# A change to a kernel

A Trainium2 kernel in raw Bass. Each change is traced through the code before it is run; then its result is given, and at the end why.

## The inputs

From the reference program:

~~~python
D_MODEL = 1024
BATCH = 1
SEQ = 128
DEPTH = 2
DEC_BATCH = 1
DEC_SEQ = 512
PAST_LEN = 256
GRID_W = 64
N_EVEN = (DEPTH + 1) // 2
N_ODD = DEPTH // 2
MIX_W = D_MODEL
HALF_W = MIX_W // 2
H_A = 4
DV_A = HALF_W // H_A
DK_A = DV_A // 2
GATE_RANK = 16
GLA_TAU = 16.0
GLA_CHUNK = 64
HD_B = 128
H_B = HALF_W // HD_B
KV_B = H_B // 2
HY_W = HALF_W
FILT_EMB = 33
FILT_BANDS = (FILT_EMB - 1) // 2
FILT_HID = 64
HY_MIN_DECAY = math.log(1e-2) / 1.5
HY_MAX_DECAY = math.log(1e-2) / 0.3
H_D = 4
V_D = HALF_W // H_D
NOPE_D = V_D
ROPE_D = NOPE_D // 2
Q_RANK = D_MODEL // 4
KV_RANK = D_MODEL // 8
FFN_H = -(-8 * D_MODEL // (3 * 256)) * 256
ROPE_THETA = 10000.0
Q_BLOCK = 128
EPS = 1e-6
EVEN_SIZES = [H_A * DK_A, H_A * DK_A, H_A * DV_A, H_A * DV_A, GATE_RANK, GATE_RANK, H_B * HD_B, KV_B * HD_B, KV_B * HD_B]
EVEN_SPLITS = [int(s) for s in np.cumsum(EVEN_SIZES)[:-1]]
IN_EVEN = sum(EVEN_SIZES)
ODD_SIZES = [3 * HY_W, Q_RANK, KV_RANK, ROPE_D]
IN_ODD = sum(ODD_SIZES)
~~~

The reference program's inputs, by name, type and shape:

~~~text
x_prompt: float32 [1, 128, 1024]
x_sample: float32 [1, 512, 1024]
state_gla_fwd: float32 [1, 1, 4, 64, 128]
state_gla_bwd: float32 [1, 1, 4, 64, 128]
cache_gqa_k: float32 [1, 1, 256, 2, 128]
cache_gqa_v: float32 [1, 1, 256, 2, 128]
cache_mla_ckv: float32 [1, 1, 256, 128]
cache_mla_kpe: float32 [1, 1, 256, 64]
c: float32 [1, 1024]
c_ctx: float32 [1024]
w_mod: float32 [2, 1024, 6144]
b_mod: float32 [2, 6144]
w_in_even: float32 [1, 1024, 2592]
w_gla_gate_f: float32 [1, 16, 256]
b_gla_gate_f: float32 [1, 256]
w_gla_gate_b: float32 [1, 16, 256]
b_gla_gate_b: float32 [1, 256]
g_gla_norm: float32 [1, 128]
g_gqa_q: float32 [1, 128]
g_gqa_k: float32 [1, 128]
w_out_even: float32 [1, 1024, 1024]
w_in_odd: float32 [1, 1024, 1984]
w_hy_conv: float32 [1, 3, 1536]
b_hy_conv: float32 [1, 1536]
hy_skip: float32 [1, 512]
w_filt1: float32 [1, 33, 64]
b_filt1: float32 [1, 64]
filt_freq: float32 [1, 64]
w_filt2: float32 [1, 64, 64]
b_filt2: float32 [1, 64]
w_filt3: float32 [1, 64, 1024]
g_mla_q: float32 [1, 256]
w_mla_qb: float32 [1, 256, 768]
g_mla_kv: float32 [1, 128]
w_mla_kvb: float32 [1, 128, 1024]
w_out_odd: float32 [1, 1024, 1024]
w_ffn_in: float32 [2, 1024, 5632]
w_ffn_out: float32 [2, 2816, 1024]
g_final: float32 [1024]
~~~

## The kernel

This version passes the check below. Parts that the changes do not touch are left out, as marked.

~~~python
from contextlib import ExitStack
import math
import numpy as np
import concourse.bass as bass
from concourse import mybir
F32 = mybir.dt.float32
F32R = mybir.dt.float32r
I8 = mybir.dt.int8
ACT = mybir.ActivationFunctionType
ALU = mybir.AluOpType
AX = mybir.AxisListType
P = 128
D = 1024
KD = D // P
LS, LP = 512, 128
T = LS + LP
# ... lines 17 to 20 left out
PAST = 256
NKEY = PAST + T
H_A, DK, DV = 4, 64, 128
# ... lines 24 to 102 left out
def build_program(nc, i_, o_):
    ctx = ExitStack()
    with ctx:
        def sem(name):
            return ctx.enter_context(nc.semaphore(name))
# ... lines 108 to 121 left out
        ident = sb("ident", [P, P])
# ... lines 123 to 153 left out
        ta = area(phase_at, phase_end)
# ... lines 155 to 161 left out
        ta = area(phase_at, phase_end)
# ... lines 163 to 165 left out
        ta = area(phase_at + 12 * 4 * HY, phase_end)
        dft = ta("dft", [P, LS // P, 2 * LS])
        dftp = ta("dftp", [P, 2 * LP])
        hsum = ta("hsum", [P, TT, HY])
        ta = area(sb_at["whi0"], sb_at["modw0"] - TT * HY * 4)
# ... lines 171 to 183 left out
        ta = area(phase_at, phase_end)
# ... lines 185 to 194 left out
        ta = area(work_at, phase_at)
# ... lines 196 to 211 left out
        ta = area(sb_at["qs"], phase_at)
        rope = ta("rope", [P, 2, LS])
        kcache = ta("kcache", [P, PAST // P, KV_B * HD])
        kout = ta("kout", [P, KV_B, HD])
        nsq = ta("nsq", [P, 2, T])
        rot = ta("rot", [P, 2, LS])
        nrs = ta("nrs", [P, 6, T])
# ... lines 219 to 226 stand in the diff
        ainv = ta("ainv", [P, 20])
        gcos = sb("gcos", [P, 4, HY], at=sb_at["modw0"])
        gsin = sb("gsin", [P, 4, HY], at=sb_at["modw1"])
# ... lines 230 to 233 left out
        ta = area(hh_at, sb_at["ident"])
# ... lines 235 to 237 left out
        ta = area(b_end, phase_end // 32 * 32 - 8192)
        ckv = ta("ckv", [P, NKEY])
        kpz = ta("kpz", [P, 2, NKEY])
        cachec = ta("cachec", [P, PAST // P, P])
        cachep = ta("cachep", [P, PAST // P, 2, ROPE])
# ... lines 243 to 245 left out
        ta = area(work_at, sb_at["modw0"])
# ... lines 247 to 250 left out
        idftp = ta("idftp", [P, 2, LP])
        ta = area(hh_at, sb_at["cq"])
# ... lines 253 to 256 left out
        dftp2 = sb("dftp2", [P, 2 * LP], at=phase_at + 16384)
        ta = area(work_at, prob_at)
# ... lines 259 to 264 left out
        ua = ctx.enter_context(nc.psum_tensor("ua", [P, 3, 512], F32))
        ub = ctx.enter_context(nc.psum_tensor("ub", [P, 3, 512], F32))
        pm = ctx.enter_context(nc.psum_tensor("pm", [P, 512], F32))
        pt = ctx.enter_context(nc.psum_tensor("pt", [P, 512], F32))
        sets = [ua, ub]
        banks = [ua[:, 0], ua[:, 1], ua[:, 2], ub[:, 0], ub[:, 1], ub[:, 2], pm[:, :], pt[:, :]]
# ... lines 271 to 281 left out
        ssq_added = sem("square_added")
# ... lines 283 to 338 left out
        kv_t = sem("new_keys_transposed")
        kv_c = sem("new_keys_copied")
        out_st = sem("outputs_stored")
# ... lines 342 to 352 stand in the diff
        g_pre = sem("gate_scaled")
        g_act = sem("gate_activated")
        hid_f = sem("hidden_ready")
# ... lines 356 to 409 left out
        N_FFN_U = sum(GROUPS) + KD * len(GROUPS)
        U_ODD = U_FFN0 + N_FFN_U
        U_OUT1 = U_ODD + 8
# ... lines 413 to 422 stand in the diff
                body(0, False)
                first = 1
            with eng.Fori(first, n // 2 - 1) as i:
# ... lines 426 to 430 left out
        def modcol(layer, tile, v):
            return mod[:, layer, tile, v:v + 1]
# ... lines 433 to 441 left out
        def _(sp):
# ... lines 443 to 455 left out
            sp.dma_start(ident[:, :], i_["c_ident"]).then_inc(s_vec, 16)
# ... lines 457 to 473 left out
            def mod_load(layer, m, s, wait=True):
                if wait:
                    sp.wait_ge(m_mm, 24 * layer + m - 1)
                src = i_["w_mod"][layer, :, bass.ds(m * 256, 256)].rearrange("(k p) n -> p k n", p=P)
# ... lines 478 to 505 left out
            sp.dma_start(vg[:, 0:PAST // P, :], i_["cache_gqa_v"][0, 0].rearrange("(t p) g c -> p t (g c)", p=P)
# ... lines 507 to 528 left out
            def ffn_loads(layer, u0, with_mod):
                t0 = 0
                for gn in GROUPS:
                    def body(i, last):
                        for j in range(2):
                            gate, up = (i_["w_ffn_in"][layer, :, bass.ds(h * FFN + t0 * P + i * 256 + j * P, P)]
# ... lines 535 to 538 left out
                            if with_mod:
                                mod_load(1, t0 + 2 * i + j + 2, j)
                    pairs(sp, gn, body)
                    u0 += gn
# ... lines 543 to 549 stand in the diff
            sp.wait_ge(m_mm, 2 * NMOD)
            sp.dma_start(gcos[:, :, :], spilled[:, 0:4]).then_inc(g_in, 16)
            sp.dma_start(gsin[:, :, :], spilled[:, 4:8]).then_inc(g_in, 16)
            sp.dma_start(gnyq[:, :], spilled[:, 8]).then_inc(g_in, 16)
# ... lines 554 to 578 left out
                sp.dma_start(wqb[:, k, 512:768].rearrange("p (h c) -> p h c", h=H_D), heads[:, :, P:P + ROPE]
                             ).then_inc(l_w, 16)
            sp.dma_start(wkvb[:, :], i_["w_mla_kvb"][0]).then_inc(l_w, 16)
            sp.dma_start(rope2[:, :, :], i_["c_rope"][:, 2:4]).then_inc(l_w, 16)
# ... lines 583 to 589 stand in the diff
                sp.wait_ge(fin_c, KD)
                dst = o_[1][0, t * P:(t + 1) * P] if t < LS // P else o_[0][0]
                sp.dma_start(dst, yout[:, t, :]).then_inc(out_st, 16)
# ... lines 593 to 644 left out
        def _(pe):
            pe.wait_ge(s_vec, 16 * 18)
            pe.transpose(pt[:, 0:P], vrow[:, :], ident[:, :])
            pe.transpose(pt[:, P:2 * P], brow[:, :], ident[:, :]).then_inc(vec_t, 1)
            def filter_layer(n):
# ... lines 650 to 655 left out
                pe.matmul(pm[0:64, 0:LS], w[:, :], src[:, 0:LS], start=True, stop=True)
                pe.matmul(pt[0:64, 0:LP], w[:, :], src[:, LS:T], start=True, stop=True).then_inc(f_mm, 1)
# ... lines 658 to 664 left out
            def filter_spectrum(n):
# ... lines 666 to 675 left out
                elif n == 9:
                    ins = pe.matmul(b, dftp[:, 0:LP], hsum[:, 4], start=True, stop=True)
                elif n == 10:
                    ins = pe.matmul(b, dftp[:, LP:2 * LP], hdif[:, 4], start=True, stop=True)
                else:
                    ins = pe.matmul(b[0:1], dftp[:, LP:LP + 1], hsum[:, 4], start=True, stop=True)
                ins.then_inc(g_mm, 1)
            filter_layer(0)
            for k in range(KD):
# ... lines 685 to 688 left out
                for t in range(TT):
# ... lines 690 to 692 left out
                    ins = pe.transpose(dst, xin[:, t, k * P:(k + 1) * P], ident[:, :])
# ... lines 694 to 711 left out
            def norm_sum(q):
                pe.wait_ge(ssq_added, KD * (q + 1))
                pe.matmul(pm[:, 0:T1], ones[:, :], ssq[:, 0:T1], start=True, stop=True)
                pe.matmul(pt[:, 0:T2], ones[:, :], ssq[:, T1:T], start=True, stop=True).then_inc(ssq_sum, 1)
# ... lines 716 to 741 left out
            def unit(u, s, kt, n, xh, xl, ready=None, turned=False, middle=None, lead=0):
# ... lines 743 to 747 left out
                if turned:
                    for t in range(TT):
# ... lines 750 to 752 left out
                        tok = slice(t * P, (t + 1) * P)
# ... lines 754 to 766 left out
            def gate_mult(n):
# ... lines 768 to 774 left out
                pe.matmul(pm[:, 0:T1], wgate[:, d, g * P:(g + 1) * P], zz[:, 0:T1], start=True, stop=True)
                pe.matmul(pt[:, 0:T2], wgate[:, d, g * P:(g + 1) * P], zz[:, T1:T], start=True, stop=True
# ... lines 777 to 802 left out
            for r in range(NPASS):
# ... lines 804 to 809 left out
                for m, (c0, c1) in enumerate(PAIRS):
# ... lines 811 to 813 left out
                    for c in range(c0, c1):
                        tok = slice(c * P, (c + 1) * P)
                        for g in range(HP):
                            col = (2 * (c - c0) + g) * P
                            for a in range(2):
                                rows = slice(64 * a, 64 * a + 64)
                                ins = pe.matmul(banks[2 * (n % 4) + a][:, col:col + P], keys[rows, g, tok],
                                                queries[rows, g, tok], start=True, stop=True)
# ... lines 822 to 824 left out
            for d in range(2):
                pe.wait_ge(st_q, 2 * d + 2)
                for c in range(TT):
                    if n >= 8:
                        pe.wait_ge(ks_c, n - 7)
                    for g in range(HP):
                        ins = pe.transpose(banks[n % 8][:, g * P:(g + 1) * P],
                                           dd[:, d, g, c * P:(c + 1) * P], ident[:, :])
# ... lines 833 to 859 left out
            for g in range(KV_B):
                for t in range(PAST // P):
                    ins = pe.transpose(ub[:, 2, (2 * g + t) * P:(2 * g + t + 1) * P], kcache[:, t, g * HD:(g + 1) * HD],
                                       ident[:, :])
            ins.then_inc(qk_t, 1)
            for n in range(6):
# ... lines 866 to 870 left out
                pe.matmul(pm[:, 0:T1], ones[:, :], nsq[:, n % 2, 0:T1], start=True, stop=True)
                pe.matmul(pt[:, 0:T2], ones[:, :], nsq[:, n % 2, T1:T], start=True, stop=True).then_inc(n_ss, 1)
            pe.wait_ge(n_ok, 6)
            pe.wait_ge(qk_c, 1)
            for g in range(KV_B):
                ins = pe.transpose(pt[:, g * P:(g + 1) * P], kg[:, g, PAST + LS:NKEY], ident[:, :])
            ins.then_inc(kv_t, 1)
            pe.wait_ge(s_const, 16)
            for n in range(6):
# ... lines 880 to 886 stand in the diff
                        pe.wait_ge(at_e, J + n - 1)
                    out = sets[n % 2][:, 0:2, :].rearrange("p b c -> p (b c)")
                    runs = ((0, 512), (512, PAST + LS)) if b < 4 else ((PAST + LS, NKEY),)
                    for k0, k1 in runs:
                        o0 = k0 if b < 4 else 0
                        parts = list(zip(q_of(h, slice(b * P, (b + 1) * P)), k_of(h, slice(k0, k1))))
                        for m, (q, k) in enumerate(parts):
                            ins = pe.matmul(out[:, o0:o0 + k1 - k0], q, k, start=m == 0, stop=m == len(parts) - 1)
# ... lines 895 to 901 stand in the diff
                    for t in range(6 if b < 4 else 1):
                        dst = ua[:, 2, t * P:(t + 1) * P] if t < 4 else ub[:, 2, (t - 4) * P:(t - 3) * P]
                        ins = pe.transpose(dst, prob[:, n % 2, t * P:(t + 1) * P], ident[:, :])
# ... lines 905 to 931 stand in the diff
            attention(0, lambda h, t: [qg[:, h, t]], lambda h, t: [kg[:, h // 2, t]],
                      lambda h, t: vg[:, t, (h // 2) * HD:(h // 2 + 1) * HD])
            def ring_unit(u, hf, s, kt, n, xh, xl, ready=None, halves=False, lead=0, middle=None):
# ... lines 935 to 958 left out
            def ffn_units(layer, q, u0, with_mod, h_in, hidden):
# ... lines 960 to 965 left out
                for gn in GROUPS:
# ... lines 967 to 982 left out
                    out_units(u0, gn, *hidden, (hid_lo, NF * layer + t0))
# ... lines 984 to 993 left out
            for t in range(TT):
                pe.wait_ge(gv_ok, 4)
                c0 = t * P if t < 4 else LS + 1
                for c in range(4):
                    ins = pe.transpose(banks[t][:, c * P:(c + 1) * P], gv[:, c, c0:c0 + P], ident[:, :])
# ... lines 999 to 1012 left out
            for c in range(4):
                ch = slice(c * P, (c + 1) * P)
# ... lines 1015 to 1017 left out
                for m in range(2):
                    ins = pe.matmul(banks[2 * c + 1][:, 0:LP], specp[:, m, ch], idftp[:, m], start=m == 0, stop=m == 1)
# ... lines 1020 to 1023 left out
            for t in range(PAST // P):
                pe.transpose(pm[:, t * P:(t + 1) * P], cachec[:, t], ident[:, :])
                ins = pe.transpose(pm[:, (2 + t) * P:(3 + t) * P], cachep[:, t].rearrange("p a c -> p (a c)"), ident[:, :])
            ins.then_inc(l_t, 1)
            pe.wait_ge(l_sq, 2)
            for a, (t0, t1) in enumerate(((0, T1), (T1, T))):
                for m in range(2):
                    ins = pe.matmul(ua[:, a, 0:t1 - t0], ones[:, :], sq[:, m, t0:t1], start=m == 0, stop=m == 1)
# ... lines 1032 to 1037 left out
            pe.matmul(pt[:, 0:LS], perm[:, 1, :], kp[:, 0:LS], start=True, stop=True).then_inc(l_sw, 1)
# ... lines 1039 to 1041 left out
            pe.transpose(pm[:, P:2 * P], kp[:, LS:T], ident[:, :]).then_inc(l_ot, 1)
# ... lines 1043 to 1067 left out
            for g in range(2):
                pe.matmul((pm, pt)[g][:, 0:LS], perm[:, 1, :], qp[:, g, 0:LS], start=True, stop=True).then_inc(l_sw, 1)
# ... lines 1070 to 1084 left out
        def _(act):
            n_step = [0]
            def after(ins):
                n_step[0] += 1
                ins.then_inc(act_step, 1)
                act.wait_ge(act_step, n_step[0])
# ... lines 1091 to 1102 left out
            def square(q, n):
                if KD * q + n >= 2:
                    act.wait_ge(ssq_added, KD * q + n - 1)
                act.activation(sq[:, n % 2], x[:, n], ACT.Square, scale=D ** -0.5).then_inc(sq_ready, 1)
# ... lines 1107 to 1112 left out
            def norm_scale(q):
                act.wait_ge(ssq_sum, q + 1)
                inv_sqrt(rstd[:, 0], ((slice(0, T1), pm[:, 0:T1]), (slice(T1, T), pt[:, 0:T2]))).then_inc(rs_ready, 1)
            norm_scale(0)
            for t in range(TT):
                if t >= 2:
                    act.wait_ge(f_fr, t - 1)
                act.activation(fdec[:, t % 2], delta[:, :], ACT.Exp, scale=negt[:, t:t + 1]).then_inc(f_dec, 1)
# ... lines 1121 to 1133 left out
            def norm():
                for k in range(KD):
                    act.wait_ge(hmod, k + 1)
                    act.activation(hhi[:, k], hbuf[:, k % 4], ACT.Copy).then_inc(h_hi, 1)
# ... lines 1138 to 1140 left out
            def w_high(u, s, width):
# ... lines 1142 to 1144 left out
                act.activation(whi[s][:, 0:width], raw[s][:, 0:width], ACT.Copy).then_inc(w_hi, 1)
            w_high(0, 0, KD * EVEN_COLS[0][1])
            norm()
            def copy_out(u, s, tiles, dst, func=ACT.Copy, scale=1.0):
                act.wait_ge(unit_done, u + 1)
                act.activation(dst[:, :, 0:T1], sets[s][:, 0:tiles, 0:T1], func, scale=scale)
                act.activation(dst[:, :, T1:T], sets[s][:, 2, 0:tiles * T2].rearrange("p (j t) -> p j t", j=tiles),
                               func, scale=scale).then_inc(unit_free[s], 1)
            for n, (c0, w) in enumerate(EVEN_COLS):
# ... lines 1154 to 1156 left out
                if n == MOD_AT:
                    act.wait_ge(gate_x, 4)
                    flat = lambda t: t[:, :, :, :].rearrange("p a g t -> p (a g t)")
                    after(act.activation(flat(lgb), flat(lga), ACT.Abs))
                    after(act.activation(flat(lgb), flat(lgb), ACT.Exp, scale=-1.0))
                    act.activation(flat(lgb), flat(lgb), ACT.Ln, bias=1.0).then_inc(gate_l, 1)
                if n == Z_U:
                    act.wait_ge(unit_done, n + 1)
                    act.activation(zz[:, 0:T1], sets[s][0:32, 0, 0:T1], ACT.Copy)
                    act.activation(zz[:, T1:T], sets[s][0:32, 2, 0:T2], ACT.Copy).then_inc(unit_free[s], 1)
                elif n == QA_U:
                    act.wait_ge(g_out, 16)
                    copy_out(n, s, 2, qa, scale=DK ** -0.5)
                elif n == KA_U:
                    copy_out(n, s, 2, ka)
                elif n in (VA_U, VA_U + 1, VG_U):
                    act.wait_ge(unit_done, n + 1)
                    dst = vg[:, PAST // P:, :] if n == VG_U else va[:, :, (n - VA_U) * 256:(n - VA_U) * 256 + 256]
                    act.activation(dst, sets[s][:, :, :].rearrange("p b c -> p (b c)")[:, 0:TT * 256]
                                   .rearrange("p (t c) -> p t c", t=TT), ACT.Copy).then_inc(unit_free[s], 1)
# ... lines 1177 to 1180 left out
                elif n == KG_U:
                    copy_out(n, s, 2, kg[:, :, PAST:NKEY])
            def level_exp(r):
                act.wait_ge(lvl_d, r + 1)
                q_, k_ = lvl_q[r % 3], lvl_k[r % 3]
                ins = act.activation(q_, q_, ACT.Exp, scale=1.0 / TAU)
                if LEVELS[r] > 1:
                    ins = act.activation(k_, k_, ACT.Exp, scale=-1.0 / TAU)
# ... lines 1189 to 1191 left out
            act.activation(q2[:, :, :], qa[:, :, :], ACT.Copy, scale=2.0).then_inc(q2_ok, 1)
            for m, (c0, c1) in enumerate(PAIRS):
                act.wait_ge(sc_mm, m + 1)
                for a in range(2):
                    src = banks[2 * m + a].rearrange("p (c t) -> p c t", t=P)
                    for e in range(2):
                        rows, cols = slice(64 * e, 64 * e + 64), slice(64 - 64 * e, 128 - 64 * e)
                        ins = act.activation(sct_heads[rows, a, 2 * c0:2 * c1, cols], src[rows, 0:2 * (c1 - c0), cols],
                                             ACT.Copy)
# ... lines 1201 to 1204 left out
            for d in range(2):
                act.wait_ge(st_d, d + 1)
                edge = cum[:, d].rearrange("p g (c t) -> p g c t", t=P)[:, :, :, P - 1 if d == 0 else 0]
                act.activation(ebl[:, d], edge, ACT.Exp, scale=1.0 / TAU)
                act.activation(dd[:, d], dd[:, d], ACT.Exp, scale=-1.0 / TAU)
                act.activation(qs[:, d], cum[:, d], ACT.Exp, scale=1.0 / TAU).then_inc(st_e, 1)
# ... lines 1211 to 1213 left out
            for c in range(TT):
# ... lines 1215 to 1217 left out
                act.activation(mf[:, (c % 2) * 512:(c % 2) * 512 + 512], banks[c], ACT.Square,
                               scale=DV ** -0.5).then_inc(o_sq, 1)
# ... lines 1220 to 1222 left out
            for c in range(TT):
                r_ = df[:, c * 512:c * 512 + 512]
                act.activation(r_, r_, ACT.Exp, scale=-0.5).then_inc(o_iv, 1)
            def head_norms(base, n_tiles, src):
                for n in range(n_tiles + 1):
                    if n < n_tiles:
                        if n >= 2:
                            act.wait_ge(n_ss, base + n - 1)
                        act.activation(nsq[:, n % 2], src(n), ACT.Square, scale=HD ** -0.5).then_inc(n_sq, 1)
                    if n >= 1:
                        m = n - 1
                        act.wait_ge(n_ss, base + m + 1)
                        act.activation(nrs[:, m, 0:T1], pm[:, 0:T1], ACT.Ln, bias=epst[:, :])
                        act.activation(nrs[:, m, T1:T], pt[:, 0:T2], ACT.Ln, bias=epst[:, :]).then_inc(n_ln, 1)
                act.wait_ge(n_ln, n_tiles)
                for m in range(n_tiles):
                    act.activation(nrs[:, m], nrs[:, m], ACT.Exp, scale=-0.5).then_inc(n_iv, 1)
            act.wait_ge(o_mm, TT)
            head_norms(0, 6, lambda n: qg[:, n] if n < H_B else kg[:, n - H_B, PAST:NKEY])
# ... lines 1242 to 1248 stand in the diff
                        width = PAST + LS if b < 4 else LP
                        act.wait_ge(at_nm, J + n + 1)
                        if n >= 2:
                            act.wait_ge(at_t, J + n - 1)
                        act.activation(prob[:, n % 2, 0:width],
                                       sets[n % 2][:, 0:2, :].rearrange("p b c -> p (b c)")[:, 0:width], ACT.Exp,
                                       bias=anmax[:, n:n + 1], scale=scale, accum_out=asum[:, n:n + 1]).then_inc(at_e, 1)
# ... lines 1256 to 1273 stand in the diff
                act.wait_ge(w_raw[s], 16 * hf + 16)
                if up is not None:
                    act.wait_ge(w_up[s], 16 * up)
                act.wait_ge(unit_done, u - 1)
                act.activation(whi[s][:, 0:width], raw[s][:, 0:width], ACT.Copy).then_inc(w_hi, 1)
            def after_next(u0, i, j, width, last, nxt, up=None):
                if last:
                    if nxt is None:
                        return
                    width, up = nxt
                ring_high(u0 + 2 * i + j + 2, (u0 + j) // 2 + i + 1, (u0 + j) % 2, width, up)
            def scaled_high(dst, n, j):
                d = dst[:, bass.ds(n, 1), :].rearrange("p a t -> p (a t)")
                x_ = x[:, bass.ds(n, 1), :].rearrange("p a t -> p (a t)")
                act.activation(d[:, 0:2], nextmod[:, j, 1], ACT.Copy)
                for v, (a, b) in enumerate(((0, LS), (LS, T))):
                    ins = act.activation(d[:, 2 + a:2 + b], x_[:, a:b], ACT.Copy, scale=nextmod[:, j, 0, v:v + 1])
                ins.then_inc(h_hi, 1)
            def out_stage(u0, width, nxt, q=None, h_out=None):
                def body(i, last):
                    for j in range(2):
# ... lines 1295 to 1304 stand in the diff
                x_count[0] += KD
            x_count = [0]
            def ffn_stage(layer, q, u0, nxt, hidden, h_out):
                t0 = 0
                for gn in GROUPS:
                    def body(i, last):
                        for j in range(2):
                            after_next(u0, i, j, 2048, last, (gn * P, None), (NF * layer + t0) // 2 + i + 2)
# ... lines 1313 to 1315 left out
                            act.wait_ge(g_pre, NF * layer + t0 + 2 * i + j + 1)
# ... lines 1317 to 1320 left out
                            act.wait_ge(hid_f, NF * layer + t0 + 2 * i + j + 1)
                            act.activation(hidden[:, bass.ds(2 * i + j, 1), :].rearrange("p a t -> p (a t)"), hidf[:, j],
                                           ACT.Copy).then_inc(hid_hi, 1)
# ... lines 1324 to 1326 left out
                    out_stage(u0, gn * P, nxt if end else (2048, (NF * layer + t0 + gn) // 2 + 1), q + 1 if end else None,
# ... lines 1328 to 1334 left out
            def middle_taps(g, units):
# ... lines 1336 to 1338 left out
                for n in range(4 * g, 4 * g + 4):
# ... lines 1340 to 1342 left out
                    act.activation((x1c, gv, x0c)[g][:, m % 4, 0:CW], uh[:, m, 1:1 + CW], ACT.Identity, bias=b,
                                   scale=w).then_inc(c_mid, 1)
            for n in range(8):
# ... lines 1346 to 1355 left out
                for j in range(2):
                    for v, (a, b) in enumerate(((0, LS), (LS, T))):
# ... lines 1358 to 1361 left out
                        else:
                            t = ckv[:, PAST + a:PAST + b] if j == 0 else kp[:, a:b]
# ... lines 1364 to 1367 left out
            for t in range(TT):
                act.wait_ge(gv_t, t + 1)
                act.wait_ge(c_ok, 12)
                act.activation(gvt[:, t], banks[t], ACT.Copy).then_inc(gv_c, 1)
            for n in range(10):
                act.wait_ge(u_mm, n + 1)
                dst = spec[:, n] if n < 8 else specp[:, n - 8]
                act.activation(dst, banks[n % 8], ACT.Copy).then_inc(u_ev, 1)
            for n in range(8):
                c, b = n // 2, n % 2
                act.wait_ge(y_f, n + 1)
                tok = slice(0, LS) if b == 0 else slice(LS, T)
                act.activation(hhi_b[:, c, tok], tmp[:, n % 2, 0:tok.stop - tok.start], ACT.Copy).then_inc(y_hi, 1)
            act.wait_ge(y_lo, 8)
            for m in range(2):
                act.activation(sq[:, m], cq[:, m], ACT.Square, scale=(2 * P) ** -0.5).then_inc(l_sq, 1)
            act.wait_ge(l_ss, 1)
            act.activation(sq[:, 0], ckv[:, PAST:NKEY], ACT.Square, scale=P ** -0.5).then_inc(l_sq, 1)
            for n in range(2):
                act.wait_ge(l_ss, n + 1)
                inv_sqrt(tmp[:, n], ((slice(0, T1), sets[n][:, 0, 0:T1]),
                                     (slice(T1, T), sets[n][:, 1, 0:T2]))).then_inc(l_rs, 1)
            act.wait_ge(l_ot, 1)
            act.activation(ckout[:, :], pm[:, 0:P + ROPE], ACT.Copy).then_inc(l_oc, 1)
            for n in range(17):
                act.wait_ge(l_mm, n + 1)
                s = sets[n % 2]
                if n < 6:
                    dst = qn[:, n] if n < 4 else qp[:, n - 4]
                    act.activation(dst[:, 0:T1], s[:, 0, 0:T1], ACT.Copy)
                    ins = act.activation(dst[:, T1:T], s[:, 1, 0:T2], ACT.Copy)
                elif n < 10:
                    ins = act.activation(kn[:, n - 6], s[:, 0:2, :].rearrange("p b c -> p (b c)")[:, 0:NKEY], ACT.Copy)
                else:
                    ins = act.activation(vm[:, n - 10], s[:, 0, :], ACT.Copy)
# ... lines 1403 to 1409 left out
            inv_sqrt(rstd[:, 0], ((slice(0, T1), pm[:, 0:T1]), (slice(T1, T), pt[:, 0:T2]))).then_inc(rs_ready, 1)
# ... lines 1411 to 1418 left out
        def _(dve):
            n_step = [0]
            def after(ins):
                n_step[0] += 1
                ins.then_inc(dve_step, 1)
                dve.wait_ge(dve_step, n_step[0])
            dve.wait_ge(vec_t, 1)
            dve.tensor_copy(vecs[:, :], pt[:, 0:NVEC]).then_inc(vec_c, 1)
            dve.tensor_copy(bmod[:, :], pt[:, P:P + 96]).then_inc(vec_c, 1)
            def add_square(q, n):
                dve.wait_ge(sq_ready, KD * q + n + 1)
                if n == 0:
                    dve.tensor_copy(ssq[:, :], sq[:, 0]).then_inc(ssq_added, 1)
                else:
                    dve.wait_ge(ssq_added, KD * q + n)
                    dve.tensor_tensor(ssq[:, :], ssq[:, :], sq[:, n % 2], ALU.add).then_inc(ssq_added, 1)
# ... lines 1435 to 1459 left out
            def mod_row(n):
# ... lines 1461 to 1463 left out
                dve.tensor_copy(modrow[:, :], pm[:, 0:256]).then_inc(m_row, 1)
# ... lines 1465 to 1487 left out
            def mod_finish(layer, m0, m1):
                dve.wait_ge(m_red, NMOD * layer + m1)
                tiles = slice(2 * m0, 2 * m1)
# ... lines 1491 to 1522 left out
            def gate_copy(n):
# ... lines 1524 to 1527 left out
                dve.tensor_scalar(lga[:, d, g, T1:T], pt[:, 0:T2], b, None, ALU.add).then_inc(gate_x, 1)
# ... lines 1529 to 1538 left out
            def decays_back():
                tiles = lambda t: t.rearrange("p g (c t) -> p (g c) t", t=P)
# ... lines 1541 to 1601 left out
            for n, (d, c) in enumerate(order):
# ... lines 1603 to 1615 left out
                after(dve.tensor_tensor(pair(st[:, d, nxt]), pair(st[:, d, c]),
                                        ebl[:, d, :, c:c + 1].to_broadcast([P, HP, 2 * DV]), ALU.mult))
                for a in range(2):
                    rows = slice(64 * a, 64 * a + 64)
# ... lines 1620 to 1624 left out
            for c in range(TT):
                tok = slice(c * P, (c + 1) * P)
# ... lines 1627 to 1629 left out
                after(dve.tensor_tensor(w_, banks[c], r_, ALU.mult))
                g = vecs[:, VEC["g_gla_norm"]:VEC["g_gla_norm"] + 1]
                after(dve.scalar_tensor_tensor(heads(w_), heads(w_), g, ra[:, :, tok], ALU.mult, ALU.mult))
                if c == 0:
                    dve.wait_ge(o_mm, TT)
                after(dve.tensor_copy(hhi[:, 0:4, tok], heads(w_)))
                dve.tensor_tensor(hlo[:, 0:4, tok], heads(w_), hhi[:, 0:4, tok].bitcast(F32),
                                  ALU.subtract).then_inc(o_fr, 1)
            dve.wait_ge(qk_t, 1)
            dve.tensor_copy(kg[:, :, 0:PAST], ub[:, 2, :].rearrange("p (g t) -> p g t", g=KV_B)).then_inc(qk_c, 1)
# ... lines 1640 to 1643 left out
            def gqa_apply(n):
                t = qg[:, n] if n < H_B else kg[:, n - H_B, PAST:NKEY]
# ... lines 1646 to 1648 left out
            def rotate(base, n, t, cs, sn, swapped):
# ... lines 1650 to 1653 left out
                after(dve.tensor_tensor(t, t, cs, ALU.mult))
                dve.tensor_tensor(t, t, rot[:, n % 2, :], ALU.add).then_inc(r_ok, 1)
            dve.wait_ge(kv_c, 1)
            for n in range(6):
# ... lines 1658 to 1664 stand in the diff
                    after(dve.tensor_reduce(amax[:, n:n + 1],
                                            sets[n % 2][:, 0:2, :].rearrange("p b c -> p (b c)")[:, 0:width],
# ... lines 1667 to 1701 stand in the diff
                if last:
                    if nxt is None:
                        return
                    width = nxt
                w_rest(u0 + 2 * i + j + 2, (u0 + j) % 2, width)
# ... lines 1707 to 1709 left out
            def next_mod(layer, half, n, j):
                for e, at in enumerate((SCALE, SHIFT)):
                    dve.tensor_copy(nextmod[:, j, e], one(mod[:, layer, bass.ds(24 * half + at + n, 1), :]))
# ... lines 1713 to 1720 left out
            def out_stage(layer, half, u0, width, nxt, q=None, h_out=None, with_mod=False):
                if q is not None:
                    dve.wait_ge(ssq_sum, q)
                    after(dve.memset(ssq[:, :], 0.0))
                if x_count[0]:
                    dve.wait_ge(x_up, x_count[0])
                def add(n, j):
                    dve.wait_ge(sq_ready, KD * q + n + 1)
                    dve.wait_ge(ssq_added, KD * q + n)
                    dve.tensor_tensor(ssq[:, :], ssq[:, :], sq[:, j], ALU.add).then_inc(ssq_added, 1)
                def body(i, last):
                    for j in range(2):
# ... lines 1733 to 1739 left out
                        for a, b, v, src in ((0, T1, 0, sets[s][:, 0, 0:T1]), (T1, LS, 0, sets[s][:, 2, 0:LS - T1]),
                                             (LS, T, 1, sets[s][:, 2, LS - T1:T2])):
                            gate = mod[:, layer, bass.ds(24 * half + GATE + n, 1), v]
# ... lines 1743 to 1747 left out
                        after_next(u0, i, j, width, last, nxt)
# ... lines 1749 to 1756 left out
            def ffn_stage(layer, q, u0, nxt, with_mod, hidden, h_out):
                t0 = 0
                for gn in GROUPS:
                    def body(i, last):
                        for j in range(2):
# ... lines 1762 to 1777 left out
                            dve.wait_ge(g_act, NF * layer + t0 + 2 * i + j + 1)
# ... lines 1779 to 1782 left out
                            dve.wait_ge(hid_hi, NF * layer + t0 + 2 * i + j + 1)
# ... lines 1784 to 1792 left out
                    out_stage(layer, 1, u0, gn * P, nxt if end else 2048, q + 1 if end else None, h_out if end else None)
# ... lines 1794 to 1799 left out
            def outer_taps(g):
                for n in range(4 * g, 4 * g + 4):
# ... lines 1802 to 1805 left out
                    after(dve.scalar_tensor_tensor(dst, uh[:, m, 0:CW], w(0), dst, ALU.mult, ALU.add))
# ... lines 1807 to 1859 left out
            for n in range(8):
                c, b = n // 2, n % 2
                dve.wait_ge(y_mm, n + 1)
                tok, at = (slice(0, LS), 0) if b == 0 else (slice(LS, T), LS + 1)
# ... lines 1864 to 1870 left out
                dve.tensor_tensor(hlo_b[:, c, tok], t_, hhi_b[:, c, tok].bitcast(F32), ALU.subtract).then_inc(y_lo, 1)
# ... lines 1872 to 1884 left out
            dve.scalar_tensor_tensor(ckv[:, PAST:NKEY], ckv[:, PAST:NKEY], g, tmp[:, 1], ALU.mult, ALU.mult).then_inc(l_n, 1)
# ... lines 1886 to 1921 left out
    arrays, ins, outs = {}, {}, []
    for name, a in [(n, np.ascontiguousarray(inputs[n])) for n in _INS] + list(host_constants().items()):
        arrays[f"in_{name}"] = a
        ins[name] = nc.dram_tensor(f"in_{name}", a.shape, mybir.dt.from_np(a.dtype), kind="ExternalInput").ap()
# ... lines 1926 to 1936 left out
~~~

## The check

Each version is built for the chip and then run in the instruction-level simulator with its race detector on. The run must end, and the outputs must be finite and agree with the reference within bounds. A version can fail by a data race, a semaphore race, a deadlock, NaN or inf, wrong values, a read of memory that it has not written, or a refusal by the build. The simulator fills memory that was never written with NaN and refuses most reads of bytes that still belong to an earlier tile.

## Change 1, to the kernel above

~~~diff
--- before.py
+++ after.py
@@ -219,8 +219,8 @@
         prob_at = 32768 + work_at
         ta = area(prob_at, phase_at)
         prob = ta("prob", [P, 2, PAST + LS])
-        probt = ta("probt", [P, (PAST + LS) // P, LS])
-        probp = ta("probp", [P, 2, LP])
+        probt = ta("probt", [P, 2, (PAST + LS) // P, P])
+        orow = ta("orow", [P, 2, P])
         amax = ta("amax", [P, 20])
         anmax = ta("anmax", [P, 20])
         asum = ta("asum", [P, 20])
@@ -342,11 +342,13 @@
         at_s = sem("att_scores")
         at_nm = sem("att_maxima")
         at_e = sem("att_exponentials")
-        at_p = sem("att_probabilities")
+        at_inv = sem("att_inverse_sums")
         at_t = sem("att_transposed")
         at_c1 = sem("att_copied_dve")
         at_c2 = sem("att_copied_act")
         at_pv = sem("att_values")
+        at_o = sem("att_rows_scaled")
+        at_ot = sem("att_rows_turned")
         at_hi = sem("att_high")
         at_lo = sem("att_rest")
         x_up = sem("x_updated")
@@ -413,10 +415,6 @@
         U_FFN1 = U_OUT1 + KD
         U_END = U_FFN1 + N_FFN_U
         JOBS = [(h, b) for h in range(4) for b in range(4)] + [(h, 4) for h in range(4)]
-        def last_of_run(n):
-            return n % 4 == 3 or n >= 16
-        def run_of(n):
-            return n // 4 if n < 16 else n - 12
         def pairs(eng, n, body, peel_first=False):
             first = 0
             if peel_first:
@@ -543,7 +541,7 @@
                     out_loads(u0, i_["w_ffn_out"][layer, t0 * P:(t0 + gn) * P], gn)
                     u0 += KD
                     t0 += gn
-            sp.wait_ge(at_lo, 8)
+            sp.wait_ge(at_lo, 20)
             out_loads(U_OUT0, i_["w_out_even"][0], KD, with_mod=True)
             ffn_loads(0, U_FFN0, True)
             sp.wait_ge(g_out, 16)
@@ -583,7 +581,7 @@
             sp.wait_ge(l_oc, 1)
             sp.dma_start(o_[6][0, 0], ckout[:, 0:P]).then_inc(out_st, 16)
             sp.dma_start(o_[7][0, 0], ckout[:, P:P + ROPE]).then_inc(out_st, 16)
-            sp.wait_ge(at_lo, 16)
+            sp.wait_ge(at_lo, 40)
             out_loads(U_OUT1, i_["w_out_odd"][0], KD)
             ffn_loads(1, U_FFN1, False)
             for t in range(TT):
@@ -880,7 +878,7 @@
                 src = qg[:, n, 0:LS] if n < H_B else kg[:, n - H_B, PAST:PAST + LS]
                 pe.matmul(banks[n][:, 0:LS], perm[:, 0, :], src, start=True, stop=True).then_inc(r_mm, 1)
             def attention(layer, q_of, k_of, v_of):
-                J, R = 20 * layer, 8 * layer
+                J = 20 * layer
                 def scores(n):
                     h, b = JOBS[n]
                     if n >= 2:
@@ -895,7 +893,7 @@
                     ins.then_inc(at_s, 1)
                 def turn(n):
                     h, b = JOBS[n]
-                    pe.wait_ge(at_p, J + n + 1)
+                    pe.wait_ge(at_e, J + n + 1)
                     if n >= 1:
                         pe.wait_ge(at_c1, J + n)
                         pe.wait_ge(at_c2, 16 * layer + min(n, 16))
@@ -905,27 +903,29 @@
                     ins.then_inc(at_t, 1)
                 def values(n):
                     h, b = JOBS[n]
-                    r = run_of(n)
                     pe.wait_ge(at_c1, J + n + 1)
                     pe.wait_ge(at_c2, 16 * layer + min(n + 1, 16))
-                    if r >= 2:
-                        pe.wait_ge(at_lo, R + r - 1)
-                    bank = (pm, pt)[r % 2]
-                    for t in range(6 if b < 4 else 1):
-                        if b < 4:
-                            ins = pe.matmul(bank[:, 0:LS], v_of(h, t), probt[:, t, :], start=t == 0, stop=t == 5)
-                        else:
-                            ins = pe.matmul(bank[:, 0:LP], v_of(h, 6), probp[:, n % 2, :], start=True, stop=True)
+                    if n >= 2:
+                        pe.wait_ge(at_lo, J + n - 1)
+                    tiles = range(6) if b < 4 else (6,)
+                    for t in tiles:
+                        ins = pe.matmul((pm, pt)[n % 2][:, 0:P], probt[:, n % 2, t % 6, :], v_of(h, t),
+                                        start=t == tiles[0], stop=t == tiles[-1])
                     ins.then_inc(at_pv, 1)
+                def turn_back(n):
+                    pe.wait_ge(at_o, J + n + 1)
+                    pe.transpose((pm, pt)[n % 2][:, P:2 * P], orow[:, n % 2, :], ident[:, :]).then_inc(at_ot, 1)
                 scores(0)
                 scores(1)
-                for n in range(len(JOBS) + 1):
+                for n in range(len(JOBS) + 2):
                     if n < len(JOBS):
                         turn(n)
                     if n + 2 < len(JOBS):
                         scores(n + 2)
-                    if n >= 1 and last_of_run(n - 1):
+                    if 0 <= n - 1 < len(JOBS):
                         values(n - 1)
+                    if 0 <= n - 2:
+                        turn_back(n - 2)
             pe.wait_ge(r_ok, 6)
             pe.wait_ge(cache_ld, 16)
             pe.wait_ge(kv_c, 1)
@@ -1242,7 +1242,7 @@
             act.wait_ge(kv_t, 1)
             act.activation(kout[:, :, :], pt[:, 0:2 * P].rearrange("p (g c) -> p g c", g=2), ACT.Copy).then_inc(kv_c, 1)
             def attention(layer, scale, dst_hi):
-                J, R = 20 * layer, 8 * layer
+                J = 20 * layer
                 for n in range(len(JOBS) + 3):
                     if n < len(JOBS):
                         h, b = JOBS[n]
@@ -1256,18 +1256,23 @@
                     m = n - 1
                     if 0 <= m < 16:
                         act.wait_ge(at_t, J + m + 1)
-                        if m >= 4 and m % 4 == 0:
-                            act.wait_ge(at_pv, R + m // 4)
-                        b = JOBS[m][1]
-                        act.activation(probt[:, 4:6, b * P:(b + 1) * P],
+                        if m >= 2:
+                            act.wait_ge(at_pv, J + m - 1)
+                        act.activation(probt[:, m % 2, 4:6, :],
                                        ub[:, 2, 0:2 * P].rearrange("p (t c) -> p t c", t=2), ACT.Copy).then_inc(at_c2, 1)
                     m = n - 2
-                    if 0 <= m < len(JOBS) and last_of_run(m):
+                    if 0 <= m < len(JOBS):
+                        act.wait_ge(at_pv, J + m + 1)
+                        act.wait_ge(at_inv, J + m + 1)
+                        if m >= 2:
+                            act.wait_ge(at_ot, J + m - 1)
+                        act.activation(orow[:, m % 2, :], (pm, pt)[m % 2][:, 0:P], ACT.Copy,
+                                       scale=ainv[:, m:m + 1]).then_inc(at_o, 1)
+                    m = n - 3
+                    if 0 <= m < len(JOBS):
                         h, b = JOBS[m]
-                        r = run_of(m)
-                        act.wait_ge(at_pv, R + r + 1)
-                        tok = slice(0, LS) if b < 4 else slice(LS, T)
-                        act.activation(dst_hi[:, 4 + h, tok], (pm, pt)[r % 2][:, 0:tok.stop - tok.start], ACT.Copy
+                        act.wait_ge(at_ot, J + m + 1)
+                        act.activation(dst_hi[:, 4 + h, b * P:(b + 1) * P], (pm, pt)[m % 2][:, P:2 * P], ACT.Copy
                                        ).then_inc(at_hi, 1)
             attention(0, HD ** -0.5, hhi)
             def ring_high(u, hf, s, width, up=None):
@@ -1295,10 +1300,10 @@
                         after_next(u0, i, j, width, last, nxt)
                         if q is not None:
                             n = 2 * i + j
+                            act.wait_ge(ssq_added, KD * q + n - 1)
                             act.wait_ge(x_up, x_count[0] + n + 1)
                             if h_out:
                                 scaled_high(h_out, n, j)
-                            act.wait_ge(ssq_added, KD * q + n - 1)
                             act.activation(sq[:, j], x[:, bass.ds(n, 1), :].rearrange("p a t -> p (a t)"),
                                            ACT.Square, scale=D ** -0.5).then_inc(sq_ready, 1)
                 pairs(act, KD, body)
@@ -1658,7 +1663,7 @@
                 t = qg[:, n, 0:LS] if n < H_B else kg[:, n - H_B, PAST:PAST + LS]
                 rotate(0, n, t, rope[:, 0, :], rope[:, 1, :], banks[n][:, 0:LS])
             def attention(layer, scale, dst):
-                J, R = 20 * layer, 8 * layer
+                J = 20 * layer
                 def maximum(n):
                     width = PAST + LS if JOBS[n][1] < 4 else LP
                     dve.wait_ge(at_s, J + n + 1)
@@ -1667,35 +1672,25 @@
                                             AX.X, ALU.max))
                     dve.tensor_scalar(anmax[:, n:n + 1], amax[:, n:n + 1], -scale, None, ALU.mult).then_inc(at_nm, 1)
                 maximum(0)
-                for n in range(len(JOBS) + 3):
-                    if n < len(JOBS):
-                        width = PAST + LS if JOBS[n][1] < 4 else LP
-                        dve.wait_ge(at_e, J + n + 1)
-                        after(dve.reciprocal(ainv[:, n:n + 1], asum[:, n:n + 1]))
-                        dve.tensor_scalar(prob[:, n % 2, 0:width], prob[:, n % 2, 0:width], ainv[:, n:n + 1], None,
-                                          ALU.mult).then_inc(at_p, 1)
+                for n in range(len(JOBS) + 4):
                     if n + 1 < len(JOBS):
                         maximum(n + 1)
-                    m = n
+                    if n < len(JOBS):
+                        dve.wait_ge(at_e, J + n + 1)
+                        dve.reciprocal(ainv[:, n:n + 1], asum[:, n:n + 1]).then_inc(at_inv, 1)
+                        b = JOBS[n][1]
+                        dve.wait_ge(at_t, J + n + 1)
+                        if n >= 2:
+                            dve.wait_ge(at_pv, J + n - 1)
+                        k = 4 if b < 4 else 1
+                        dve.tensor_copy(probt[:, n % 2, 0:k, :], ua[:, 2, 0:k * P].rearrange("p (t c) -> p t c", t=k)
+                                        ).then_inc(at_c1, 1)
+                    m = n - 3
                     if 0 <= m < len(JOBS):
-                        b = JOBS[m][1]
-                        dve.wait_ge(at_t, J + m + 1)
-                        if b < 4:
-                            if m >= 4 and m % 4 == 0:
-                                dve.wait_ge(at_pv, R + m // 4)
-                            dve.tensor_copy(probt[:, 0:4, b * P:(b + 1) * P],
-                                            ua[:, 2, :].rearrange("p (t c) -> p t c", t=4)).then_inc(at_c1, 1)
-                        else:
-                            if m >= 18:
-                                dve.wait_ge(at_pv, R + run_of(m) - 1)
-                            dve.tensor_copy(probp[:, m % 2], ua[:, 2, 0:P]).then_inc(at_c1, 1)
-                    m = n - 2
-                    if 0 <= m < len(JOBS) and last_of_run(m):
                         h, b = JOBS[m]
-                        r = run_of(m)
-                        dve.wait_ge(at_hi, R + r + 1)
-                        tok = slice(0, LS) if b < 4 else slice(LS, T)
-                        dve.tensor_tensor(dst[1][:, 4 + h, tok], (pm, pt)[r % 2][:, 0:tok.stop - tok.start],
+                        dve.wait_ge(at_hi, J + m + 1)
+                        tok = slice(b * P, (b + 1) * P)
+                        dve.tensor_tensor(dst[1][:, 4 + h, tok], (pm, pt)[m % 2][:, P:2 * P],
                                           dst[0][:, 4 + h, tok].bitcast(F32), ALU.subtract).then_inc(at_lo, 1)
             attention(0, HD ** -0.5, (hhi, hlo))
             def after_next(u0, i, j, width, last, nxt):
~~~

### Trace

1. Hunks in order.
- SBUF area at `prob_at`: `probt` becomes [P,2,6,128], `probp` goes, `orow` [P,2,128] comes, and `amax`/`anmax`/`asum`/`ainv` shift.
- Semaphores: `at_p` goes; `at_inv`, `at_o`, `at_ot` come.
- Helpers `last_of_run` and `run_of` go.
- SP waits on `at_lo` change: 8 to 20, 16 to 40.
- PE: `turn` waits `at_e`; `values` runs per job with probabilities stationary; `turn_back` transposes into columns P:2P of pm/pt.
- ACT: `at_c2` copy by slot, new scaled copy to `orow`, high part per job.
- ACT `out_stage`: the wait on `ssq_added` moves ahead of `x_up` and `scaled_high`.
- DVE: scaling of `prob` removed, reciprocal signals, copy by slot, low part at m = n-3.

2. Space. Old `probt` is 6·512·4 = 12288 bytes, `probp` 1024. New `probt` is 2·6·128·4 = 6144, `orow` 1024. The area shrinks by 6144 bytes, inside the same range. The shifted statistics lie on bytes `probt` used before. The first writer, `maximum(0)`, waits `at_s`, and PE issues scores only after `r_ok` 6 and `kv_c` in layer 0.

3. Shapes. For b < 4, tiles are 0..5: lhsT = `probt[:, n%2, t, :]`, keys by queries, and rhs = `v_of(h,t)`, keys by 128. The output is queries by channels, 128 columns. For b = 4, `tiles = (6,)`, `6 % 6 = 0`, and V tile 6 holds keys 768..895. DVE copies k = 1 tile into index 0 there. `start` and `stop` fall on first and last in both cases. The `orow` multiply by `ainv[:, m:m+1]` is per partition, and partitions are queries there, so the normalisation is on the right axis. The transpose gives channels by queries, and `b*P:(b+1)*P` with b = 4 is 512..640, equal to LS..T. The values agree with the old computation, only normalised later.

4. Operands. `scale` as a [P,1] pointer is legal on ScalarE. The new fp32 transpose goes to 128 fp32 columns of one bank. DVE's low part has one PSUM input and one SBUF input. All legal.

5. Is `prob` safe without the DVE pass? `turn(n)` waits `at_e` J+n+1, that is exp n complete. exp n waits `at_t` J+n-1, so turn n-2 is complete. Two slots, closed.

6. `probt` slots. c1(m) and c2(m) for m >= 2 wait `at_pv` J+m-1, so values 0..m-2 are done. For m = 2 the value is 1: values(0). For m = 17 DVE waits 16: values(15). `values(n)` waits c1 J+n+1 and c2 16·layer + min(n+1,16). Job 16 needs only index 0, written by DVE. Closed.

7. Turn banks ua[2], ub[2]. turn(n) waits c1 J+n and c2 min(n,16): the readers of n-1 are done. For n = 0 in layer 0, `qk_c` and `r_ok` 6 precede. In layer 1 turn(0) waits exp(0), which sits behind ACT's own evacuations and behind `at_nm`, hence behind earlier DVE work.

8. Do pm and pt collide? values(m) waits `at_lo` J+m-1: low parts 0..m-2 done, so o, hi and lo of m-2 are finished with that bank. turn_back(m) waits `at_o` J+m+1, so ACT's read of columns 0:P ended before PE writes P:2P. hi(m) waits `at_ot`, lo(m) waits `at_hi`, and o(m+2) waits `at_pv` m+3, which follows lo(m). At every moment one engine holds a given bank. The start flag of values(m) clears bits of the whole bank, but the transposed data of m-2 has been consumed. values(0) and values(1) have no `at_lo` wait: in layer 0 `kv_c` and `n_ok` 6 cover the last readers, and c1/c2 of job 0 come later still on DVE and ACT queues. In layer 1 the same c1/c2 waits cover them.

9. `orow`: o(m) waits `at_ot` J+m-1, so turn_back(m-2) has read the slot; turn_back(m) waits `at_o`. `ainv` column m is ordered by `at_inv`, and `asum` by `at_e`. The reciprocal lacks `after`, yet no DVE instruction reads `ainv`.

10. Could the four queues form a cycle? Trips:
- First: scores(0), scores(1), turn(0) needs exp(0), which needs max(0). PE trip 0 then scores(2) after exp(0). DVE trip 0: max(1) after scores(1), c1(0) after turn(0).
- Middle, PE trip 5: turn(5) needs exp(5), c1(4), c2(4). c2(4) is in ACT trip 5 after exp(5), needing values(2), PE trip 3. scores(7) needs exp(5). values(4) needs c1(4), c2(4), lo(2). lo(2) is DVE trip 5, after max(6) (scores(6), PE trip 4), c1(5) (turn(5), and values(3) of PE trip 4), and hi(2), ACT trip 5. ACT trip 5 first does o(3), needing values(3) from PE trip 4, and hi(2) needs turn_back(2) of PE trip 4. turn_back(3) needs o(3). No back edge.
- Last: PE trip 20 values(19) waits `at_lo` 18, lo(17) at DVE trip 20, after hi(17) in ACT trip 20, whose turn_back(17) is PE trip 19. turn_back(19) is PE trip 21, hi(19) ACT trip 22, lo(19) DVE trip 22. DVE trip 23 does nothing.
The chain ends.

11. Totals. `at_lo` rises by 20 per layer: SP waits 20 and 40, both reachable and both final. A left-out consumer with an old threshold cannot be seen. The output weights are loaded only behind SP's wait, so PE units using them come after the last low part, and `ring_high` waits `w_raw` too.

12. Moved wait. `ssq_added` >= KD·q+n-1 needs add(n-2), which needs square(n-2), issued by ACT in an earlier trip. At n = 0 it needs KD·q-1, at n = 1 KD·q, already met. A cycle would require DVE to wait for `h_hi` of unit n before add(n-2); the DVE body lines are left out, so this is not settled, though the two-slot `sq` suggests add lags by at most one. All waits for the square still precede it, so no race arises.

13. Removed names: every printed use of `at_p`, `R`, `run_of`, `last_of_run`, `probp` is gone. Three semaphores added and one removed; the full count cannot be formed.

14. Weighing. No fault was found. The riskiest new access is turn_back writing the bank that ACT has just read and DVE reads afterwards; `pe.wait_ge(at_o, J + n + 1)` with `pe.wait_ge(at_lo, J + n - 1)` closes it. Residual doubt rests on unseen `at_lo` waits and the DVE part of `out_stage`. The forecast is a pass.

Verdict before the run: it passes the check (chance of passing: 82 in 100).

### Result

The version passed the check. It also gave the right result on a Trainium2 chip.

## Why change 1 passed

A near version failed with a data race:

~~~text
PsumBankConflict: PSUM bank conflict (core 0): Activation READ(pm) and the earlier PE WRITE(pm) both use PSUM bank 6, partitions 0-31, and nothing orders them: the earlier instruction is PE instruction #1741 and engine Activation is only synchronized with PE instructions through #1728.
Prior Instruction I-2984 :  PE Matmult out=[dt.float32@pm_set+128:[[512, 128], [1, 128]]] in=[dt.float32@vg_105_set+1024:[[1792, 128], [1, 128]], dt.float32@probt_128_set+1280:[[1536, 128], [1, 128]]] start_tensor_calc=False stop_tensor_calc=False tile_size=(128, 128) tile_position=(0, 0) 
[cut]
~~~

From that version to this one (the hunks that bear on the fault; 6 others are left out):

~~~diff
--- before.py
+++ after.py
@@ -910,18 +906,14 @@
                     pe.wait_ge(at_c1, J + n + 1)
                     pe.wait_ge(at_c2, 16 * layer + min(n + 1, 16))
-                    if n >= 4:
-                        pe.wait_ge(at_o, J + n - 3)
+                    if n >= 2:
+                        pe.wait_ge(at_lo, J + n - 1)
                     tiles = range(6) if b < 4 else (6,)
                     for t in tiles:
-                        ins = pe.matmul(pm[:, (n % 4) * P:(n % 4 + 1) * P], probt[:, n % 2, t % 6, :], v_of(h, t),
+                        ins = pe.matmul((pm, pt)[n % 2][:, 0:P], probt[:, n % 2, t % 6, :], v_of(h, t),
                                         start=t == tiles[0], stop=t == tiles[-1])
                     ins.then_inc(at_pv, 1)
                 def turn_back(n):
-                    r = run_of(n)
                     pe.wait_ge(at_o, J + n + 1)
-                    if r >= 1 and (n >= 16 or n % 4 == 0):
-                        pe.wait_ge(at_lo, R + r)
-                    b = JOBS[n][1] % 4
-                    pe.transpose(pt[:, b * P:(b + 1) * P], orow[:, n % 2, :], ident[:, :]).then_inc(at_ot, 1)
+                    pe.transpose((pm, pt)[n % 2][:, P:2 * P], orow[:, n % 2, :], ident[:, :]).then_inc(at_ot, 1)
                 scores(0)
                 scores(1)
@@ -1275,12 +1267,12 @@
                         if m >= 2:
                             act.wait_ge(at_ot, J + m - 1)
-                        act.activation(orow[:, m % 2, :], pm[:, (m % 4) * P:(m % 4 + 1) * P], ACT.Copy,
+                        act.activation(orow[:, m % 2, :], (pm, pt)[m % 2][:, 0:P], ACT.Copy,
                                        scale=ainv[:, m:m + 1]).then_inc(at_o, 1)
                     m = n - 3
-                    if 0 <= m < len(JOBS) and last_of_run(m):
+                    if 0 <= m < len(JOBS):
                         h, b = JOBS[m]
                         act.wait_ge(at_ot, J + m + 1)
-                        tok = slice(0, LS) if b < 4 else slice(LS, T)
-                        act.activation(dst_hi[:, 4 + h, tok], pt[:, 0:tok.stop - tok.start], ACT.Copy).then_inc(at_hi, 1)
+                        act.activation(dst_hi[:, 4 + h, b * P:(b + 1) * P], (pm, pt)[m % 2][:, P:2 * P], ACT.Copy
+                                       ).then_inc(at_hi, 1)
             attention(0, HD ** -0.5, hhi)
             def ring_high(u, hf, s, width, up=None):
@@ -1695,10 +1687,9 @@
                                         ).then_inc(at_c1, 1)
                     m = n - 3
-                    if 0 <= m < len(JOBS) and last_of_run(m):
+                    if 0 <= m < len(JOBS):
                         h, b = JOBS[m]
-                        r = run_of(m)
-                        dve.wait_ge(at_hi, R + r + 1)
-                        tok = slice(0, LS) if b < 4 else slice(LS, T)
-                        dve.tensor_tensor(dst[1][:, 4 + h, tok], pt[:, 0:tok.stop - tok.start],
+                        dve.wait_ge(at_hi, J + m + 1)
+                        tok = slice(b * P, (b + 1) * P)
+                        dve.tensor_tensor(dst[1][:, 4 + h, tok], (pm, pt)[m % 2][:, P:2 * P],
                                           dst[0][:, 4 + h, tok].bitcast(F32), ALU.subtract).then_inc(at_lo, 1)
             attention(0, HD ** -0.5, (hhi, hlo))
~~~

The easiest place to break was the PSUM traffic between PE, ACT and DVE. In the near version every job's `values` wrote a 128-column slot of `pm` (`(n % 4) * P`), and its only direct wait for ACT's reads of `pm` was for `at_o` at `J + n - 3`, from `n >= 4` on. PE could therefore write job n's columns while ACT copied job n-1's columns from the same bank.

The message shows this: a PE write at `pm_set+128`, the slot with n % 4 = 1, against an ACT read of `pm`. ACT was synchronized with PE only through #1728, and the write is #1741. The read was likely the previous job's scaled copy; the printed part does not name its columns. Disjoint columns do not help, because the PSUM page's rule, which the message applies, is per bank and 32-partition quadrant.

Now `(pm, pt)[n % 2]` puts adjacent jobs in different banks. `pe.wait_ge(at_lo, J + n - 1)` holds `values(n)` until DVE's last read of job n-2, the bank's previous user. `at_pv`, `at_o`, `at_ot` and `at_hi` pass the bank within a job from PE to ACT, PE, ACT and DVE, and `at_lo` passes it back to PE for the job two later. That needs `at_hi` and `at_lo` once per job, hence 20 and 40 on SP. The rotation costs no deadlock: `values(4)` needs the low part of job 2, whose data come from PE's trip 4 or earlier; the copy ahead of it in DVE's queue needs `turn(5)`, which PE issues before `values(4)`.

The trace in hindsight. The forecast was right. Step 8 decided it: it followed one bank through the five handovers and across to job m+2; step 10 showed that the waits close no cycle. Recounted, `at_lo` reaches 18 before `values(19)`, and the last low part falls in DVE trip 22. 

Step 12 rested on left-out DVE lines and a guess from the two slots of `sq`; the result settles that the moved `ssq_added` wait does not deadlock. Step 11's doubt about unseen `at_lo` waits is settled by the pass as well. Step 8's cover for `values(0)` and `values(1)` in layer 1 was argued only loosely, by queue position; the race detector reported nothing there, and the chip gave the right result.

To carry over. When per-job matmul results move into PSUM with another engine reading each one, check that the next job's write goes to another bank or waits for the last read of this bank; separate columns of one bank do not count. Then check that the added wait reaches back far enough to close no cycle.
